# A change to a kernel

A Trainium2 kernel in Tile. Each change is traced through the code before it is run; then its result is given, and at the end why.

## The inputs

From the reference program:

~~~python
D_MODEL = 2048
BATCH = 1
SEQ = 256
DEPTH = 1
HEAD_DIM = 128
NSA_HEADS = 8
NSA_KV_HEADS = 2
NSA_GROUP = NSA_HEADS // NSA_KV_HEADS
CMP_BLOCK = 32
CMP_STRIDE = 16
CMP_HIDDEN = 256
SEL_BLOCK = 64
SEL_TOP = 8
WINDOW = 512
MLA_HEADS = 8
MLA_Q_RANK = 384
MLA_KV_RANK = 256
MLA_NOPE_DIM = 128
MLA_ROPE_DIM = 64
MLA_V_DIM = 128
ROPE_THETA = 10000.0
D_FF = 5632
Q_BLOCK = 128
EPS = 1e-6
NEG = -1e30
FORCE_SCORE = 1e4
NSA_WIDTH = NSA_HEADS * HEAD_DIM
MLA_WIDTH = MLA_HEADS * MLA_V_DIM
MIX_WIDTH = NSA_WIDTH + MLA_WIDTH
NSA_KV_WIDTH = NSA_KV_HEADS * HEAD_DIM
MLA_QK_DIM = MLA_NOPE_DIM + MLA_ROPE_DIM
IN_SPLITS = (NSA_WIDTH,) + (NSA_KV_WIDTH,) * 6 + (NSA_HEADS * 3, MLA_Q_RANK, MLA_KV_RANK, MLA_ROPE_DIM)
IN_DIM = sum(IN_SPLITS)
kernel_name = "hybrid_nsa_mla_macaron_layer"
~~~

The reference program's inputs, by name, type and shape:

~~~text
x: float32 [1, 256, 2048]
ffn1_norm: float32 [1, 2048]
ffn1_w_gate: float32 [1, 2048, 5632]
ffn1_w_up: float32 [1, 2048, 5632]
ffn1_w_down: float32 [1, 5632, 2048]
mix_norm: float32 [1, 2048]
w_in: float32 [1, 2048, 3288]
nsa_q_norm: float32 [1, 128]
nsa_k_norm: float32 [1, 3, 128]
nsa_cmp_pos_k: float32 [1, 32, 128]
nsa_cmp_w1_k: float32 [1, 4096, 256]
nsa_cmp_w2_k: float32 [1, 256, 128]
nsa_cmp_pos_v: float32 [1, 32, 128]
nsa_cmp_w1_v: float32 [1, 4096, 256]
nsa_cmp_w2_v: float32 [1, 256, 128]
mla_q_a_norm: float32 [1, 384]
mla_w_uq: float32 [1, 384, 1536]
mla_kv_a_norm: float32 [1, 256]
mla_w_ukv: float32 [1, 256, 2048]
mla_q_norm: float32 [1, 192]
mla_k_norm: float32 [1, 192]
out_norm_nsa: float32 [1, 1024]
out_norm_mla: float32 [1, 1024]
w_out: float32 [1, 2048, 2048]
ffn2_norm: float32 [1, 2048]
ffn2_w_gate: float32 [1, 2048, 5632]
ffn2_w_up: float32 [1, 2048, 5632]
ffn2_w_down: float32 [1, 5632, 2048]
~~~

## The kernel

This version passes the check below. Parts that the changes do not touch are left out, as marked.

~~~python
from contextlib import ExitStack
import numpy as np
import concourse.bass as bass
from concourse import mybir
F32 = mybir.dt.float32
F32R = mybir.dt.float32r
I32 = mybir.dt.int32
AF = mybir.ActivationFunctionType
ALU = mybir.AluOpType
PSUM = bass.MemoryType.PSUM
P = 128
T = 256
D = 2048
C = D // P
FF = 5632
NF = FF // P
CHS = (4, 6, 6, 6, 6, 6, 6, 4)
FROM = [sum(CHS[:k]) for k in range(len(CHS))]
LAST = len(CHS) - 1
NG = 4
EPS = 1e-6
BIG = -1e30
RAW, SPLIT = 4, 4
BANKS = {"acc": (0, 1, 2, 3), "s": (4, 5), "t": (6, 7), "m": (0, 1, 2, 3, 4, 5, 6), "u": (7,)}
NEVER = 1e9
TOKENS = "0g1c"
WEAVE = "abababab"
MERGE = [(m[0], int(m[1:])) for m in "q0 q1 k0 k1 p0 q2 p1 k2 p2 q3 p3 k3 p4 p5 p6 p7 p8 p9 p10 p11 p12 p13 p14 p15".split()]
PACE = 3.0
FINE = (1, 3, 5)
G_FFN1, G_MIX, G_FFN2 = 0, 16, 32
G_ONSA, G_OMLA, G_CKV, G_CQ = 48, 56, 64, 66
G_NQ, G_NK, G_MQ, G_MK = 69, 70, 73, 74
NPAR = 75
def _layout(inp):
    f = {k: np.asarray(v)[0] for k, v in inp.items()}
    o = {}
    def cols(v, n):
        return v.reshape(n, P).T
    o["x"] = f["x"].T.reshape(C, P, T).transpose(1, 0, 2)
    o["xt"] = f["x"].reshape(2, P, NG, 512).transpose(2, 1, 0, 3)
    o["par"] = np.concatenate(
        [cols(f["ffn1_norm"], 16), cols(f["mix_norm"], 16), cols(f["ffn2_norm"], 16),
# ... lines 44 to 47 left out
    for n in ("ffn1", "ffn2"):
        w = np.stack([f[f"{n}_w_gate"][:, :2 * P], f[f"{n}_w_up"][:, :2 * P]], axis=1)
        o[f"{n}_first"] = w.reshape(4, 4, P, 2, 2, P).transpose(0, 2, 1, 4, 3, 5).reshape(4, P, 4 * 4 * P)
        for m in ("gate", "up"):
            w = f[f"{n}_w_{m}"]
            o[f"{n}_{m}"] = w.reshape(C, P, NF, P).transpose(2, 1, 0, 3).reshape(NF, P, C * P)
        w = f[f"{n}_w_down"]
        b = w[:FROM[LAST] * P].reshape(FROM[LAST] // 2, 2, P, NG // 2, 2, 512)
        b = np.stack([b[:, 0, :, :, 1], b[:, 1, :, :, 0], b[:, 1, :, :, 1], b[:, 0, :, :, 0]], axis=2)
        o[f"{n}_down"] = b.transpose(0, 3, 1, 2, 4).reshape(FROM[LAST] // 2, NG // 2, P, 2048)
        b = w[FROM[LAST] * P:].reshape(CHS[LAST] // 2, 2, P, NG, 512)
        o[f"{n}_rest"] = b.transpose(0, 3, 2, 1, 4).reshape(CHS[LAST] // 2, NG, P, 1024)
    w = f["w_in"]
    def rows4(lo, hi):
        return w[:, lo:hi].reshape(4, 4, P, hi - lo).transpose(0, 2, 1, 3).reshape(4, P, 4 * (hi - lo))
# ... lines 63 to 73 left out
    o["w_ukv"] = f["mla_w_ukv"].reshape(2, P, 4, 512).transpose(2, 1, 0, 3).reshape(4, P, 2 * 512)
    o["w_out"] = f["w_out"].reshape(2, 2, 4, P, NG, 512).transpose(0, 4, 1, 3, 2, 5).reshape(2, NG, 2, P, 4 * 512)
    o["ident"] = np.eye(P, dtype=np.float32)
    o["fold"] = np.concatenate([np.eye(64), np.eye(64)]).astype(np.float32)
# ... lines 78 to 94 left out
    o["rot"] = np.concatenate([cs, cs], axis=2).reshape(2, P, 2, 64).transpose(1, 2, 0, 3)
    return {k: np.ascontiguousarray(v) for k, v in o.items()}
def _emit(tc, a, out):
    with ExitStack() as es:
        es.enter_context(tc.manual_schedule())
        _Layer(tc, a, out, es).run()
class _Engine:
    def __init__(self, layer, eng, cost, scalar=0.0):
        self.layer, self.eng, self.cost, self.scalar, self.clk = layer, eng, cost, scalar, 0.0
    def __getattr__(self, name):
        f = getattr(self.eng, name)
        def call(*args, **kw):
            r = f(*args, **kw)
            aps = [x for x in args if isinstance(x, bass.AP)]
            ins = aps[1:] + [v for k, v in kw.items() if k not in ("out", "accum_out") and isinstance(v, bass.AP)]
            out = kw["out"] if "out" in kw else aps[0]
            n = 1
# ... lines 112 to 127 left out
class _Layer:
    def __init__(self, tc, a, out, es):
        self.tc, self.nc, self.a, self.out = tc, tc.nc, a, out
        self.es = es
        self.cp = es.enter_context(tc.tile_pool(name="cp", bufs=1))
        self.wp = es.enter_context(tc.tile_pool(name="wp", bufs=1))
        self.sp = es.enter_context(tc.tile_pool(name="sp", bufs=1))
        self.ps = es.enter_context(tc.tile_pool(name="ps", bufs=1, space=PSUM))
# ... lines 136 to 141 left out
        self.V = _Engine(self, tc.nc.vector, lambda name, n: 0.07 + n * 0.00104, 0.06)
        self.G = _Engine(self, tc.nc.gpsimd, lambda name, n: 0.155 + n * (0.0004 if name == "memset" else 0.0021))
    def span(self, ap):
        step, lo = ap.ap[0][0], ap.offset
        lo = lo % step if step else lo
        return lo, lo + sum(s * (n - 1) for s, n in ap.ap[1:]) + 1
    def wrote(self, ap, t):
        d = self.times.setdefault(ap.tensor.name, {})
        d[self.span(ap)] = t
    def when(self, ap):
        lo, hi = self.span(ap)
        return max((t for (a, b), t in self.times.get(ap.tensor.name, {}).items() if a < hi and lo < b), default=0.0)
    def mark(self, key, *aps):
        self.ev[key] = max([self.pe.clk] + [self.when(x) for x in aps])
    def at(self, *keys):
        return lambda: max(self.ev.get(k, NEVER) for k in keys)
    def fresh(self, *aps):
        return max(self.when(x) for x in aps)
    def spawn(self, gen, rank=0):
        n = sum(t[2] < rank + (rank > 0) for t in self.side)
        self.side.insert(n, [0.0, gen, rank])
    def weave(self, order, **streams):
        for c in order:
            to = self.n_used + 2
            while self.n_used < to:
                yield next(streams[c])
        for g in streams.values():
            yield from g
    def go(self, dense, until=None):
        dense, hold = list(dense), 0.0
        def due(w):
            return w() if callable(w) else w
        def step(gen):
            w = next(gen, StopIteration)
            return 0.0 if w is None else w
        while dense or (self.side if until is None else until not in self.ev):
            now = self.pe.clk
            while self.half and self.when(self.half[0][1]) <= now:
                self.finish()
            while self.arrived() <= now:
                self.ahead()
            for t in self.side:
                if due(t[0]) <= now and (t[2] < 2 or self.V.clk <= now + PACE):
                    t[0] = step(t[1])
                    if t[0] is StopIteration:
                        self.side.remove(t)
                    break
            else:
                if dense and due(hold) <= now:
                    hold = step(dense[0])
                    if hold is StopIteration:
                        dense.pop(0)
                        hold = 0.0
                else:
                    self.pe.clk = min([max(due(t[0]), self.V.clk - PACE if t[2] > 1 else 0.0) for t in self.side] + ([due(hold)] if dense else [])
                                      + [self.when(x[1]) for x in self.half[:1]] + [self.arrived()])
                    assert self.pe.clk < NEVER, "nothing can go on"
    def bank(self, tag="t"):
        b = BANKS[tag][self.turns.get(tag, 0) % len(BANKS[tag])]
        self.turns[tag] = self.turns.get(tag, 0) + 1
        t = self.ps.tile([P, 512], F32, name=f"ps_{tag}", tag=f"b{b}", bufs=1)
        self.used[b] = t.tensor.name
        return t
    def leave(self, *banks):
        self.free.update(x.tensor.name for x in banks)
    def slot(self, tag="t", n=1):
        def when():
            i = self.turns.get(tag, 0)
            u = [self.used[b] for b in (BANKS[tag][(i + j) % len(BANKS[tag])] for j in range(n)) if b in self.used]
            return max([self.seen.get(x, 0.0) if x in self.free else NEVER for x in u], default=0.0)
        return when
    def mm(self, out, l, r, start, stop):
        n = 1
        for s in r.shape[1:]:
            n *= s
        self.pe_time((1 if r.dtype == F32R and n >= 256 else 4) * n, l, r, out)
        self.nc.tensor.matmul(out, l, r, start=start, stop=stop)
    def pe_time(self, cols, l, r, out):
        pe = self.pe
        pe.clk = max(pe.clk, self.when(l), self.when(r))
        tick = int(pe.clk / 3.413)
        if tick != self.tick[0]:
            self.tick = [tick, 0, tick == self.tick[0] + 1 and self.tick[1] >= 3060]
        self.tick[1] += cols
        pe.clk += cols / (2400 if self.tick[2] else 1200) + 0.0025
        self.wrote(out, pe.clk + 0.25)
    def turn(self, out, src, ident=None):
        self.pe_time(256, src, src, out)
        self.nc.tensor.transpose(out, src, self.ident if ident is None else ident)
    def mm3(self, out, L, R, start, stop):
        self.mm(out, L[0], R[0], start, False)
        self.mm(out, L[0], R[1], False, False)
        self.mm(out, L[1], R[0], False, stop)
    def mm2(self, out, L, R, start, stop):
        self.mm(out, L[0], R, start, False)
        self.mm(out[:, 0], L[1], R[:, 0], False, stop)
    def split(self, hi, lo, src, gain=None):
        if gain is None:
            self.S.copy(hi, src)
            self.V.tensor_sub(lo, src, hi.bitcast(F32))
        else:
            self.S.activation(hi, src, AF.Copy, scale=gain)
            self.V.scalar_tensor_tensor(lo, src, gain, hi.bitcast(F32), op0=ALU.mult, op1=ALU.subtract)
    def rsqrt(self, y, x, tag, scale, add):
        V, G = self.V, self.G
        v, w, t = (self.sp.tile(list(y.shape), F32, name=f"nw_{n}", tag=f"nw_{n}{tag}") for n in "vwt")
        v, w, t = (z[:y.shape[0]] for z in (v, w, t))
        V.tensor_scalar(v, x, scale, add, op0=ALU.mult, op1=ALU.add)
        V.tensor_scalar(w, x, -0.5 * scale, -0.5 * add, op0=ALU.mult, op1=ALU.add)
        V.tensor_scalar(y.bitcast(I32), v.bitcast(I32), 1, None, op0=ALU.logical_shift_right)
# ... lines 252 to 259 left out
        G.tensor_mul(v, v, t)
        G.tensor_scalar(v, v, 1.875, None, op0=ALU.add)
        G.tensor_mul(y, y, v)
    def plan(self):
        seq, way = [], 1
        for k, n in enumerate(CHS):
            gs = [("G", k, i, q) for i in range(0 if k else 2, n) for q in range(4)]
            if not k:
                seq += [("F", 0, 0, 0)] + gs
                continue
            ds = [("D", k - 1, g, j) for g in range(2)[::way] for j in range(CHS[k - 1] // 2)]
            way = -way
            for i, d in enumerate(ds):
                a, b = (len(gs) * x // len(ds) for x in (i, i + 1))
                if n >= len(ds):
                    a, b = (x // 4 * 4 for x in (a, b))
                seq.append(d)
                seq += gs[a:b]
        seq += [("L", LAST, g, q) for g in range(NG) for q in range(CHS[LAST] // 2)]
        return seq
    def weights(self):
        a = self.a
        seq, parts, at = [], [], {}
        def part(key, src, lo, n, kind=None):
            if key not in at:
                at[key] = len(seq)
                seq.append(src)
            parts.append([at[key], lo, n, False, kind])
        def tile(key, src, sizes):
            for i, n in enumerate(sizes):
                part(key, src, sum(sizes[:i]), n)
        def ffn(n):
            for what, k, i, q in self.plan():
                if what == "F":
                    for r in range(4):
                        tile((n, what, r), a[f"{n}_first"][r], [1024, 1024] if parts else [512, 512, 1024])
                elif what == "G":
                    i += FROM[k]
                    part((n, what, i, q // 2), a[f"{n}_{('gate', 'up')[q // 2]}"][i], q % 2 * 1024, 1024)
                elif what == "D":
                    src = a[f"{n}_down"][FROM[k] // 2 + q, i]
                    for kind, (lo, w) in enumerate(((0, 1024), (1024, 1024), (0, 1024), (1024, 512))):
                        part((n, what, k, i, q), src, lo, w, kind)
                else:
                    part((n, what, i, q), a[f"{n}_rest"][q, i], 0, 1024)
        def rows(x, w):
            for i in range(4):
                tile((x.tensor.name, w, i, len(seq)), x[i], [2 * w, 2 * w])
        ffn("ffn1")
        for i in range(0, 4, 2):
            for half in range(2):
                for j in range(2):
                    part(("cmp", i + j), a["w_cmp"][i + j], half * 1024, 1024)
        for x, y in (("w_sel", "w1k"), ("w_win", "w1v")):
            for n, c in enumerate(WEAVE):
                i = WEAVE[:n].count(c)
                tile((x, c, i), a[x if c == "a" else y][i], [1024, 1024])
        for m in TOKENS:
            rows(*{"c": (a["w_ckv"], 320), "g": (a["w_gcq"], 408), "0": (a["w_q"][0], 512), "1": (a["w_q"][1], 512)}[m])
        for m, i in MERGE:
            src, sizes = {"q": (a["w_uq"][i % 4], [768, 384]), "k": (a["w_ukv"][i % 4], [1024]),
                          "p": (a["w_out"][i // 8, i // 2 % 4, i % 2], [1024, 1024])}[m]
            tile(("merge", m, i), src, sizes)
        ffn("ffn2")
        self.seq = seq
        for r in range(len(seq)):
            [p for p in parts if p[0] == r][-1][3] = True
        self.width = [max(p[1] + p[2] for p in parts if p[0] == r) for r in range(len(seq))]
        self.sums = {}
        self.parts = [tuple(p) for p in parts]
        self.raw, self.done, self.before, self.half = {}, {}, {}, []
        self.n_load = self.n_split = self.n_used = 0
    def fetch(self, out, src, free=0.0):
        self.nc.sync.dma_start(out, src)
        n = 1
        for x in out.shape:
            n *= x
        self.dma = max(self.dma, max(free, self.pe.clk) + 1.5) + n * 4 / 360e3
        self.wrote(out, self.dma + 0.1)
    def place(self):
        t = self.raw[self.n_load] = self.wp.tile([P, 2048], F32, name="raw", tag="raw", bufs=RAW)
        self.n_load += 1
        return t
    def load(self, free=0.0):
        if self.n_load < len(self.seq):
            n = self.n_load
            self.fetch(self.place()[:, :self.width[n]], self.seq[n], free)
    def arrived(self):
        if self.n_split >= min(self.n_used + SPLIT, len(self.parts)):
            return NEVER
        if self.parts[self.n_split][0] not in self.raw:
            return NEVER
        return self.when(self.source(self.n_split))
    def coming(self):
        return self.parts[self.n_used][2]
    def source(self, i):
        r, lo, n, _, kind = self.parts[i]
        return (self.sums if kind in (2, 3) else self.raw)[r][:, lo:lo + n]
    def ahead(self):
        r, lo, n, last, kind = self.parts[self.n_split]
        if self.n_split in self.before:
            self.before.pop(self.n_split)()
        if kind == 0:
            b = self.raw[r].rearrange("p (a n) -> p a n", n=512)
            self.sums[r] = self.ap.tile([P, 1536], F32, name="tsum", tag="tsum")
            t = self.sums[r].rearrange("p (a n) -> p a n", n=512)
            self.V.tensor_add(t[:, 0], b[:, 0], b[:, 3])
            self.V.tensor_add(b[:, 3], b[:, 1], b[:, 3])
            self.V.tensor_add(t[:, 1], t[:, 0], b[:, 1])
            self.V.tensor_add(t[:, 2], t[:, 1], b[:, 2])
        hi_t = self.wp.tile([P, 1024], F32R, name="w_hi", tag="w_hi", bufs=SPLIT)
        lo_t = self.wp.tile([P, 1024], F32R, name="w_lo", tag="w_lo", bufs=SPLIT)
        hi, lw, raw = hi_t[:, :n], lo_t[:, :n], self.source(self.n_split)
        self.S.copy(hi, raw)
        self.done[self.n_split] = (hi, lw)
        self.half.append((self.n_split, hi, lw, raw, last))
        self.n_split += 1
    def finish(self):
        _, hi, lw, raw, last = self.half.pop(0)
        self.V.tensor_sub(lw, raw, hi.bitcast(F32))
        if last:
            self.load(self.V.clk)
    def take(self, inner):
        while self.n_split <= self.n_used:
            self.ahead()
        while self.half and self.half[0][0] <= self.n_used:
            self.finish()
        w = self.done.pop(self.n_used)
        return [t.rearrange("p (k n) -> p k n", n=inner) for t in w]
    def norm_chunk(self, h, c, gain):
        self.split(h[:, c, 0], h[:, c, 1], self.xT[c], self.par[:, gain + c:gain + c + 1])
        self.mark(("h", gain, c), h[:, c])
    def columns(self, g):
        return self.x[:, :, g * 512:g * 512 + 512]
    def norm_group(self, h, g, gain, ssq):
        x = self.columns(g)
        yield self.fresh(x)
        for i in range(0, 4, 2):
            yield self.slot()
            pt = self.bank().rearrange("p (c t) -> p c t", c=2)
            for c in range(2):
                for tb in range(2):
# ... lines 402 to 408 left out
        for tb in range(2):
            junk = self.sp.tile([P, 512], F32, name="junk", tag="junk")
            self.S.activation(junk, x[:, tb], AF.Square, accum_out=ssq[:, tb, g:g + 1])
        self.mark(("sq", g), ssq)
    def add_square(self, ssq, x):
        first = self.sum_of is not ssq
        self.sum_of = ssq
        self.n_sum = 1 if first else self.n_sum + 1
        s = ssq if first else self.ap.tile([P, T], F32, name="sqp", tag="sqp")
        self.G.tensor_mul(s, x, x)
        if not first:
            self.G.tensor_add(ssq, ssq, s)
        if self.n_sum == C:
            self.mark("sum", ssq)
    def scratch(self):
        yield lambda: 0.0 if self.n_sq < 2 else NEVER
        self.n_sq += 1
        return self.ap.tile([P, T], F32, name="sq", tag="sq", bufs=2)
    def token_norm(self, ssq, n, key):
        yield self.fresh(ssq)
        yield self.slot()
        p = self.bank()
        for tb in range(2):
            self.mm(p[:, tb:tb + 1], ssq[:, tb * P:tb * P + P], self.ones, True, True)
        rc = self.cp.tile([P, 2], F32, name="rc", tag="rc" + key)
        self.rsqrt(rc, p[:, 0:2], "b", 1.0 / n, EPS)
        self.leave(p)
        return rc
    def spread(self, key, ssq):
        if key == "f1":
            yield self.at("sum")
            self.rc = yield from self.token_norm(ssq, D, key)
        else:
            yield self.at(*(("sq", g) for g in range(NG)))
            for g in range(NG):
                self.ev.pop(("sq", g))
            yield self.fresh(ssq)
            self.rc = self.cp.tile([P, 2], F32, name="rc", tag="rc" + key)
            s = self.sp.tile([P, 2], F32, name="ss", tag="ss")
# ... lines 448 to 450 left out
        yield self.slot()
        p = self.bank()
        for tb in range(2):
            self.turn(p[:, tb * P:tb * P + P], self.rc[:, tb:tb + 1].to_broadcast([P, P]))
        r = self.ap.tile([P, T], F32, name="rb", tag="rb")
        self.S.copy(r, p[:, :T])
        self.leave(p)
        self.rb = r
        self.rq = self.cp.tile([P, 2], F32, name="rq", tag="rq")
        self.V.tensor_scalar(self.rq, self.rc, 0.25, None, op0=ALU.mult)
        self.mark("rb" + key)
    def new_h(self):
        return self.cp.tile([P, C, 2, T], F32R, name="h", tag="h")
    def new_ssq(self):
        return self.cp.tile([P, 2, NG], F32, name="ssg", tag="ssg")
    def ffn(self, ap, h, ssq, after, first):
        key, gain = ("f1", G_FFN1) if first else ("f2", G_FFN2)
        V, S = self.V, self.S
        self.ap = ap
        raw, acts, kept = {}, {}, {}
        def swish(banks, pg, pu, k, i):
            n, (j, m) = FROM[k] + i, divmod(i, 2)
            yield self.at("rb" + key, *([("act", key, n - 1)] if n else []))
            yield self.fresh(pg, pu)
            g, t = (ap.tile([P, T], F32, name=f"ff_{x}", tag=f"ff_{x}", bufs=2) for x in "gt")
            V.tensor_mul(g, pg, self.rb)
            S.activation(t, g, AF.Tanh, scale=0.5)
            yield self.fresh(t)
            V.scalar_tensor_tensor(g, t, 1.0, g, op0=ALU.add, op1=ALU.mult)
            if m == 0:
                if n:
                    yield self.at(("pair", key, n // 2 - 1))
                raw[j] = ap.tile([P, 8, P], F32, name="asum", tag="asum")
            r = raw[j]
            if k == LAST:
                dst = r[:, 2 * m:2 * m + 2]
            else:
                dst = r[:, 0:3:2] if m else r[:, 1:8:6]
            V.tensor_mul(dst, g.rearrange("p (a t) -> p a t", a=2), pu.rearrange("p (a t) -> p a t", a=2))
            self.leave(*banks)
            self.mark(("act", key, n), dst)
            if not m:
                return
            yield self.fresh(r)
            if k == LAST:
                f, r = acts[k][:, j, :, :4], r[:, :4]
            else:
                f = acts[k][:, j]
                V.tensor_sub(r[:, 3:5], r[:, 7:8].to_broadcast([P, 2, P]), r[:, 1:3])
                V.tensor_sub(r[:, 5], r[:, 1], r[:, 4])
                V.tensor_sub(r[:, 6], r[:, 0], r[:, 5])
                r = r[:, :7]
                yield self.fresh(r)
            S.copy(f[:, 0], r)
            yield self.fresh(f[:, 0])
            V.tensor_sub(f[:, 1], r, f[:, 0].bitcast(F32))
            self.mark(("form", key, k, j), f)
            self.mark(("pair", key, n // 2))
        def squares():
            ssq = ap.tile([P, T], F32, name="ssq", tag="ssq")
            for c in range(C):
                yield self.fresh(self.xT[c])
                self.add_square(ssq, self.xT[c])
            yield lambda: self.when(ssq) + 3.0
            yield from self.spread(key, ssq)
        self.spawn(squares() if first else self.spread(key, ssq))
        def room(g):
            if g not in kept:
                kept[g] = ap.tile([P, 7, 512], F32, name=f"sum{g}", tag=f"sum{g}")
            return kept[g]
        def halves(x):
            return x.rearrange("p (a n) -> p a n", a=2)
        def turnover(banks, k, g, first):
            out = room(g)
            for b, x in enumerate(banks):
                yield self.fresh(x)
                if first:
                    S.copy(out[:, b], x)
                else:
                    V.tensor_add(out[:, b], x, out[:, b])
                self.leave(x)
            self.mark(("kept", key, g), out)
            if k == LAST - 1:
                self.spawn(combine(g))
        def combine(g):
            s = room(g)
            x = self.x[:, :, g * 1024:g * 1024 + 1024].rearrange("p t (a n) -> p t a n", a=2)
            yield self.fresh(s)
            if first:
                yield self.at(("x", 2 * g), ("x", 2 * g + 1))
            V.tensor_sub(s[:, 4], s[:, 4], s[:, 0])
            yield
            V.tensor_add(s[:, 5], s[:, 5], s[:, 4])
            yield
            V.tensor_sub(s[:, 6], s[:, 6], s[:, 5])
            yield
            V.tensor_add(s[:, 4:6], s[:, 4:6], s[:, 3:4].to_broadcast([P, 2, 512]))
            yield
            V.tensor_add(s[:, 1], s[:, 0], s[:, 1])
            yield
            V.tensor_add(s[:, 0], s[:, 4], s[:, 2])
            yield
            for tb in range(2):
                V.scalar_tensor_tensor(x[:, tb], s[:, 5 * tb:5 * tb + 2], self.rq[:, tb:tb + 1], x[:, tb], op0=ALU.mult, op1=ALU.add)
                yield
            self.mark(("sum", key, g))
        def added(ps, g):
            x = self.columns(g)
            yield self.fresh(*ps)
            for tb in range(2):
                V.scalar_tensor_tensor(x[:, tb], ps[tb], self.rq[:, tb:tb + 1], x[:, tb], op0=ALU.mult, op1=ALU.add)
            self.leave(*ps)
            yield from after(g)
        def dense():
            plan = self.plan()
            ds = [x[1:3] for x in plan if x[0] == "D" and x[3] == 0]
            nxt = {a: b for a, b in zip(ds, ds[1:])}
            was = {b: a for a, b in zip(ds, ds[1:])}
            began = {next(d for d, e in zip(ds, ds[1:]) if d[1] == g and e[1] != g) for g in range(2)}
            banks, p = None, None
            for what, k, i, q in plan:
                if what == "F" or (what, i, q) == ("G", 0, 0):
                    acts[k] = ap.tile([P, 3, 2, 7, P], F32R, name="act", tag="act", bufs=2)
                if what == "F":
                    yield self.slot("acc", 4)
                    pb = [self.bank("acc")[:, :T] for _ in range(4)]
                    c = 0
                    while c < C:
                        yield self.at(*(("h", gain, x) for x in range(c, c + self.coming() // 512)))
                        w = self.take(P)
                        for j in range(w[0].shape[1] // 4):
                            for b in range(4):
                                self.mm3(pb[b], [x[:, 4 * j + b] for x in w], (h[:, c, 0], h[:, c, 1]), c == 0, c == C - 1)
                            c += 1
                            if j + 1 < w[0].shape[1] // 4:
                                yield
                        self.n_used += 1
                        yield
                    for b in range(2):
                        self.spawn(swish(pb[2 * b:2 * b + 2], pb[2 * b], pb[2 * b + 1], 0, b))
                elif what == "G":
                    if q == 0:
                        yield self.slot("u" if k else "s", 1)
                        p = self.bank("u" if k else "s")
                    m, half = divmod(q, 2)
                    w = self.take(P)
                    for c in range(8):
                        cc = half * 8 + c
                        self.mm3(halves(p)[:, m], [x[:, c] for x in w], (h[:, cc, 0], h[:, cc, 1]), cc == 0, cc == C - 1)
                        if c in FINE:
                            yield
                    self.n_used += 1
                    yield
                    if q == 3:
                        self.spawn(swish([p], halves(p)[:, 0], halves(p)[:, 1], k, i))
                elif what == "D":
                    if first and k == 0 and q == 0:
                        for g in (2 * i, 2 * i + 1):
                            self.fetch(self.columns(g), self.a["xt"][g])
                            self.mark(("x", g), self.columns(g))
                    new = q == 0 and (k == 0 or was[k, i][1] != i)
                    if new:
                        yield self.slot("m", 7)
                        banks = [self.bank("m") for _ in range(7)]
                    yield self.at(("form", key, k, q))
                    f = acts[k][:, q]
                    to = nxt.get((k, i))
                    end = q == CHS[k] // 2 - 1 and (to is None or to[1] != i)
                    for sums in (((1, 0), (6, 2)), ((0, 1), (3, 5)), ((4, 3), (5, 4)), ((2, 6),)):
                        w = self.take(512)
                        for j, (l, o) in enumerate(sums):
                            self.mm3(banks[o], (f[:, 0, l], f[:, 1, l]), [x[:, j] for x in w], new, end)
                        self.n_used += 1
                        yield
                    if end:
                        self.spawn(turnover(banks, k, i, (k, i) in began))
                else:
                    if q == 0:
                        yield self.at(("sum", key, i // 2))
                        yield self.slot("acc", 2)
                        p = [self.bank("acc"), self.bank("acc")]
                    w = self.take(512)
                    yield self.at(("form", key, k, q))
                    f = acts[k][:, q]
                    for j in range(2):
                        for tb in range(2):
                            self.mm3(p[tb], (f[:, 0, 2 * j + tb], f[:, 1, 2 * j + tb]), (w[0][:, j], w[1][:, j]),
                                     q + j == 0, q + 1 == CHS[k] // 2 and j == 1)
                            if tb + j < 2:
                                yield
                    self.n_used += 1
                    yield
                    if q + 1 == CHS[k] // 2:
                        self.spawn(added(p, i))
        self.go([dense()], "rb" + key if first else None)
    def mix(self, h, ssq, after):
        sp, a = self.sp, self.a
        V, S, G = self.V, self.S, self.G
        par = self.par
        mm, turn = self.mm, self.turn
        with self.tc.tile_pool(name="mx", bufs=1) as mx, ExitStack() as early, ExitStack() as lately:
            self.ap = mx
            pool = [mx, early.enter_context(self.tc.tile_pool(name="ea", bufs=1))]
            def const(name, shape, where=0):
                t = pool[where].tile(shape, F32, name=name, tag=name)
                self.fetch(t, a[name])
                return t
            def tile(shape, name, tag=None, bufs=1, dt=F32):
                return pool[0].tile(shape, dt, name=name, tag=tag or name, bufs=bufs)
            def brief(shape, name, tag=None, bufs=1, dt=F32):
                return pool[1].tile(shape, dt, name=name, tag=tag or name, bufs=bufs)
            def dot(out, x, n):
                junk = sp.tile([P, 512], F32, name="junk", tag="junk")[:x.shape[0]]
                V.tensor_tensor_reduce(out=junk[:, :n], in0=x, in1=x, scale=1.0, scalar=0.0,
                                       op0=ALU.mult, op1=ALU.add, accum_out=out)
# ... lines 666 to 686 left out
            def tokens(n, then):
                yield self.slot("acc", 2)
                p = [self.bank("acc"), self.bank("acc")]
                for q in range(8):
                    w = self.take(n)
# ... lines 692 to 700 left out
                    yield
                self.spawn(then(p))
            def cmp_in():
                for i in range(0, 4, 2):
                    p = []
                    for half in range(2):
                        for j in range(2):
                            if half == 0:
                                yield self.slot("acc", 1)
                                p.append(self.bank("acc").rearrange("p (a t) -> p a t", a=2))
                            yield self.at(*(("h", G_MIX, half * 8 + x) for x in range(8)))
                            w = self.take(P)
# ... lines 713 to 718 left out
                            if i + half + j == 0:
                                self.spawn(self.spread("m", ssq))
                            if half:
                                self.spawn(cmp_evict(i + j, p[j]))
                            yield
            def cmp_evict(i, p):
                yield self.at("rbm")
                t = yield from self.scratch()
                S.copy(t, p[:, 1])
                yield self.fresh(t)
                V.tensor_add(t, p[:, 0], t)
                self.leave(p)
                V.tensor_mul(ct[:, i], t, self.rb)
                self.n_sq -= 1
                self.mark(f"ct{i}")
            b = tile([P, 32, 2, 2, 32], "bsp", "mha", dt=F32R)
            blocks = b.rearrange("p j a g n -> p j (a g n)")
            def clear():
                yield self.at("rbm")
                G.memset(b.bitcast(F32), 0.0)
                self.mark("zero", b)
            self.spawn(clear())
            def windows(kv):
                yield self.at(f"ct{2 * kv}", f"ct{2 * kv + 1}", "zero")
                f = brief([P, 2, 32, 15], "blk", bufs=2)
                for g in range(2):
                    row = ct[:, 2 * kv + g]
                    win = bass.AP(tensor=row.tensor, offset=row.offset, ap=[row.ap[0], [1, 32], [16, 15]])
                    V.tensor_add(f[:, g], win, pos[:, kv][:, :, None].to_broadcast([P, 32, 15]))
                if kv:
# ... lines 749 to 755 left out
            def hidden(kv):
                yield self.at(f"blk{kv}")
                yield self.slot("s")
                p = self.bank("s")[:, :256]
                for q in range(8):
                    w = self.take(256)
# ... lines 762 to 770 left out
                if kv == 0:
                    self.mark("hk")
                self.spawn((finish_v if kv else finish_k)(e))
            def gelu(e):
                yield self.fresh(e)
                yield self.slot()
                pt = self.bank()[:, :P].rearrange("p (b n) -> p b n", b=2)
                for b in range(2):
                    mm(pt[:, b], e[:, b * P:b * P + P], fold, True, True)
# ... lines 780 to 792 left out
            def finish_k(e):
                hk = yield from gelu(e)
                yield self.slot()
                pk = self.bank()[:64, :P]
                for b in range(2):
                    mm(pk, hk[:, b], w2[0][:, b], b == 0, b == 1)
# ... lines 799 to 810 left out
                yield self.slot()
                pt = self.bank()[:, :64]
                turn(pt, kc[:64], self.ident[:64, :64])
                V.tensor_scalar(kcT.rearrange("p g n -> p (g n)"), pt, par[:, G_NK:G_NK + 1], None, op0=ALU.mult)
                self.leave(pt)
                self.mark("kcT", kcT)
            def finish_v(e):
# ... lines 818 to 821 left out
                yield self.slot()
                pv = self.bank()[:, :256].rearrange("p (g d) -> p g d", g=2)
                for g in range(2):
                    for b in range(2):
# ... lines 826 to 832 left out
            def keys(m):
                def then(p):
# ... lines 835 to 858 left out
                    for i in range(2):
                        yield self.fresh(ktok[i])
                        yield self.slot()
                        pt = self.bank().rearrange("p (g t) -> p g t", g=2)
                        for tb in range(2):
                            for g in range(2):
# ... lines 865 to 870 left out
            def waiting(shape):
                n = len(wait)
                wait.append(None)
                yield self.at("late", *([f"left{n - 3}"] if n > 2 else []))
                return n, brief([P] + shape, "wait", bufs=3)
            def latent(i, x, n, b0):
# ... lines 877 to 885 left out
                for b in range(k):
                    yield self.fresh(x[:, :, b])
                    yield self.slot()
                    pt = self.bank()
                    for tb in range(2):
                        turn(pt[:, tb * P:tb * P + P], x[:, tb, b])
# ... lines 892 to 896 left out
            def latent_q(p):
# ... lines 898 to 904 left out
                self.leave(*p)
                self.spawn(latent(1, t, n, 2))
                yield self.fresh(gate)
                V.tensor_scalar(gate, gate, 1.0, None, op0=ALU.add)
# ... lines 909 to 911 left out
            def latent_kv(p):
# ... lines 913 to 918 left out
                self.leave(*p)
                self.spawn(latent(0, t, n, 0))
                yield self.fresh(krope)
                for tb in range(2):
# ... lines 923 to 925 left out
            def queries(g):
                def then(p):
# ... lines 928 to 943 left out
                    for i in range(0, 4, 2):
                        yield self.slot()
                        pt = self.bank().rearrange("p (h t) -> p h t", h=2)
                        for j in range(2):
                            for tb in range(2):
# ... lines 949 to 955 left out
            def up_q(i):
                yield self.at("cT1", "late")
                yield self.slot("acc", 2)
                p = yield from self.up(cT, 2, 3, 384)
                self.spawn(up_q_end(i, p))
            def up_k(i):
                yield self.at("cT0")
                yield self.slot("acc", 2)
                p = yield from self.up(cT, 0, 2, 512)
                self.spawn(up_k_end(i, p))
            def arrays():
                if not mla:
                    m = self.cp.tile([P, 32, T], F32, name="mla", tag="h")
                    mla["v"] = m[:, 0:8].rearrange("p (a h) (b d) -> p a (h b) d", a=2, b=2)
                    mla["kT"], mla["qT"], mla["kr"], mla["qr"] = m[:, 8:16], m[:, 16:24], m[:, 24:28], m[:, 28:32]
            def up_turn(src, rope, i, dst, dst_r, g):
                pt = self.bank().rearrange("p (h t) -> p h t", h=2)
                for j in range(2):
                    for tb in range(2):
# ... lines 975 to 978 left out
                yield self.slot()
                pt = self.bank()[:, :T]
                for tb in range(2):
                    turn(pt[:, tb * P:tb * P + P], rope[:, tb].rearrange("p h d -> p (h d)"))
# ... lines 983 to 985 left out
            def up_q_end(i, p):
                arrays()
                ss = brief([P, 2, 2], "mss", bufs=8)
                rs = brief([P, 2, 2], "mrs", bufs=8)
                n, t = yield from waiting([2, 3, P])
                qs = t.rearrange("p a b d -> p a (b d)").rearrange("p a (h d) -> p a h d", h=2)
                for tb in range(2):
                    S.copy(qs[:, tb], p[tb][:, :384].rearrange("p (h d) -> p h d", h=2))
                self.leave(*p)
                self.spawn(up_q_rest(i, n, qs, ss, rs), 2)
            def up_q_rest(i, n, qs, ss, rs):
                yield self.fresh(qs)
# ... lines 998 to 1013 left out
            def up_k_end(i, p):
                ss = brief([P, 2, 2], "mss", bufs=8)
                rs = brief([P, 2, 2], "mrs", bufs=8)
                kv = [x.rearrange("p (h m d) -> p h m d", h=2, m=2) for x in p]
                n, t = yield from waiting([2, 3, P])
                ks = t[:, :, :2]
                for tb in range(2):
                    S.copy(ks[:, tb], kv[tb][:, :, 0])
                    S.copy(mla["v"][:, tb, 2 * i:2 * i + 2], kv[tb][:, :, 1])
                self.leave(*p)
                self.spawn(up_k_rest(i, n, ks, ss, rs), 2)
            def up_k_rest(i, n, ks, ss, rs):
                yield self.at("kr")
# ... lines 1027 to 1046 left out
            def rows(m):
                return tokens(*{"c": (320, latent_kv), "g": (408, latent_q), "0": (512, queries(0)), "1": (512, queries(1))}[m])
            self.spawn(windows(0))
            self.spawn(windows(1))
            self.go([cmp_in(), self.weave(WEAVE, a=tokens(512, keys(0)), b=hidden(0)), self.weave(WEAVE, a=tokens(512, keys(1)), b=hidden(1)),
                     rows(TOKENS[0])], "vcR")
            early.close()
            pool[1] = lately.enter_context(self.tc.tile_pool(name="la", bufs=1))
            self.mark("late")
            oss = [mx.tile([P, T], F32, name=f"oss{i}", tag=f"oss{i}") for i in range(2)]
            HALF = ((0, 128), (128, 256))
# ... lines 1058 to 1086 left out
            def soft(e, z, m, mode, lo, n, tb, s, bias):
                V.tensor_tensor_reduce(out=e[:, lo:lo + n], in0=s, in1=bias[:, lo:lo + n], scale=-1.0, scalar=3e38,
                                       op0=ALU.add, op1=ALU.min, accum_out=m[:, tb, mode:mode + 1])
                S.activation(e[:, lo:lo + n], e[:, lo:lo + n], AF.Exp, scale=-1.0, bias=m[:, tb, mode:mode + 1],
                             accum_out=z[:, tb, mode:mode + 1])
            def flip(e):
                yield self.slot()
                pt = self.bank()[:, :384]
                for i in range(3):
                    turn(pt[:, i * P:i * P + P], e[:, i * P:i * P + P])
                w = brief([P, 384], "p_t", bufs=4)
                S.copy(w, pt)
                self.leave(pt)
                return w
            def weigh(po, w, v, first, last):
                mm(po, v(0), w[:, :T], first, False)
                mm(po[:, P:], v(1), w[:, T:], False, last)
            def gather(po, kb, gain, ss, first):
                mh = mhs[kb // 8][:, kb % 8]
                S.activation(mh[:, 0], po, AF.Copy, scale=par[:, gain:gain + 1])
                s = ss
                if not first:
                    s = mx.tile([P, T], F32, name="sq", tag="sq", bufs=2)
                S.activation(s, po, AF.Square)
                V.scalar_tensor_tensor(mh[:, 1], po, par[:, gain:gain + 1], mh[:, 0].bitcast(F32),
                                       op0=ALU.mult, op1=ALU.subtract)
                self.leave(po)
                if not first:
                    V.tensor_add(ss, ss, s)
            biases = {}
            def bias(hd):
                if hd <= 8:
                    biases[hd] = t = brief([P, 384], "bias", bufs=2)
                    self.fetch(t, a["alibi"][hd] if hd < 8 else a["mask"])
# ... lines 1121 to 1162 left out
            def mla_head(hd):
                i, j = divmod(hd, 2)
                H = hd + 8
# ... lines 1166 to 1199 left out
            def out_norm(half):
                yield self.at(f"o{8 * half + 7}")
                ro[half] = yield from self.token_norm(oss[half], 1024, f"o{half}")
                self.mark(f"ro{half}", ro[half])
# ... lines 1204 to 1225 left out
            def projected(half, g, ps):
                yield self.at(f"ro{half}")
                yield self.fresh(ro[half], *ps)
                x = self.columns(g)
                for tb in range(2):
                    V.scalar_tensor_tensor(x[:, tb], ps[tb], ro[half][:, tb:tb + 1], x[:, tb], op0=ALU.mult, op1=ALU.add)
                self.leave(*ps)
                if half == 1:
                    yield from after(g)
# ... lines 1235 to 1246 left out
            self.go([rows(m) for m in TOKENS[1:]]
                    + [{"q": up_q, "k": up_k, "p": project}[m](i) for m, i in MERGE], "late")
    def up(self, cT, b0, nb, n):
        p = [self.bank("acc"), self.bank("acc")]
        b = 0
# ... lines 1252 to 1264 left out
    def rope(self, out, src, gain, rot, tile, heads):
        V = self.V
        sh = [P, 2, heads, 64]
        g = tile(sh, "ro_g")
        c = tile(sh, "ro_c")
        V.tensor_mul(g, src, gain[:, None, None, :].to_broadcast(sh))
        V.tensor_mul(c, g, rot[:, 0][:, :, None, :].to_broadcast(sh))
        V.tensor_mul(g, g, rot[:, 1][:, :, None, :].to_broadcast(sh))
        V.tensor_sub(out[:, :, :, :32], c[:, :, :, :32], g[:, :, :, 32:])
        V.tensor_add(out[:, :, :, 32:], c[:, :, :, 32:], g[:, :, :, :32])
    def run(self):
        nc, a = self.nc, self.a
        self.weights()
        self.x = self.cp.tile([P, 2, D], F32, name="x")
        self.par = self.cp.tile([P, NPAR], F32, name="par")
        self.ident = self.cp.tile([P, P], F32, name="ident")
        self.ones = self.cp.tile([P, 1], F32, name="ones")
# ... lines 1282 to 1286 left out
        for n, name in enumerate(ph):
            nxt = {}
            def after(g, nxt=nxt, n=n):
                if n + 1 < len(ph):
                    if not nxt:
                        nxt["h"], nxt["ssq"] = self.new_h(), self.new_ssq()
                    yield from self.norm_group(nxt["h"], g, gains[ph[n + 1]], nxt["ssq"])
                else:
                    x = self.columns(g)
                    for tb in range(2):
                        nc.sync.dma_start(self.out[g, :, tb], x[:, tb])
            if name == "mix":
                self.mix(h, ssq, after)
            else:
                with self.tc.tile_pool(name="act", bufs=1) as ap:
# ... lines 1302 to 1306 left out
    def begin(self, ap, h, gain):
        a = self.a
        xT = [ap.tile([P, 14, T], F32, name=f"sum{g}", tag=f"sum{g}") for g in range(2)]
# ... lines 1310 to 1319 left out
            def norm(x=x):
                for i in x:
                    self.norm_chunk(h, i, gain)
# ... lines 1323 to 1325 left out
def kernel(**inputs):
# ... lines 1327 to 1331 left out
    aps = {k: nc.dram_tensor(f"in_{k}", v.shape, mybir.dt.from_np(v.dtype), kind="ExternalInput").ap()
           for k, v in arrays.items()}
    out = nc.dram_tensor("out_0_dram", (NG, P, 2, 512), F32, kind="ExternalOutput").ap()
# ... lines 1335 to 1340 left out
~~~

## The check

Each version is built for the chip and then run in the instruction-level simulator with its race detector on. The run must end, and the outputs must be finite and agree with the reference within bounds. A version can fail by a data race, a semaphore race, a deadlock, NaN or inf, wrong values, a read of memory that it has not written, or a refusal by the build. The simulator fills memory that was never written with NaN and refuses most reads of bytes that still belong to an earlier tile. Tile gives a tile its slot at its first write; tiles of one tag take their slots in the order in which the code first writes them, while other ready work may be reordered; a deadlock over slots is found when the kernel is built. The race detector takes semaphore waits and drains, with what follows from them, as order. Queue order serves between TensorE's matmuls and transposes, except in the row-tile case below; on another engine it does not order a compute instruction's write after an earlier compute instruction's read, whatever the distance. It also counts as data races, when nothing orders them, two engines on one PSUM bank and 32-partition quadrant, reads included; two matmuls from different row tiles of one tiling mode into one bank and quadrant; and two Pool instructions in which different Q7 cores both read or both write the same 16 partitions, the cores being counted from each operand's start partition. A wait on an engine's compute instruction covers its earlier compute instructions. Most reads of SBUF or PSUM bytes last written under another tensor's name are refused, padding included.

## Change 1, to the kernel above

~~~diff
--- before.py
+++ after.py
@@ -14,13 +14,13 @@
 C = D // P
 FF = 5632
 NF = FF // P
-CHS = (4, 6, 6, 6, 6, 6, 6, 4)
+CHS = (6, 6, 6, 6, 6, 6, 4, 4)
 FROM = [sum(CHS[:k]) for k in range(len(CHS))]
 LAST = len(CHS) - 1
 NG = 4
 EPS = 1e-6
 BIG = -1e30
-RAW, SPLIT = 4, 4
+RAW, SPLIT = 3, 5
 BANKS = {"acc": (0, 1, 2, 3), "s": (4, 5), "t": (6, 7), "m": (0, 1, 2, 3, 4, 5, 6), "u": (7,)}
 NEVER = 1e9
 TOKENS = "0g1c"
@@ -275,7 +275,7 @@
                     a, b = (x // 4 * 4 for x in (a, b))
                 seq.append(d)
                 seq += gs[a:b]
-        seq += [("L", LAST, g, q) for g in range(NG) for q in range(CHS[LAST] // 2)]
+        seq += [("L", LAST, 2 * g + i, q) for g in range(NG // 2) for q in range(CHS[LAST] // 2) for i in range(2)]
         return seq
     def weights(self):
         a = self.a
@@ -359,14 +359,20 @@
         r, lo, n, last, kind = self.parts[self.n_split]
         if self.n_split in self.before:
             self.before.pop(self.n_split)()
-        if kind == 0:
+        if kind is not None:
             b = self.raw[r].rearrange("p (a n) -> p a n", n=512)
-            self.sums[r] = self.ap.tile([P, 1536], F32, name="tsum", tag="tsum")
+            if kind == 0:
+                while any(self.parts[x[0]][4] is not None for x in self.half):
+                    self.finish()
+                self.sums[r] = self.ap.tile([P, 1536], F32, name="tsum", tag="tsum")
             t = self.sums[r].rearrange("p (a n) -> p a n", n=512)
-            self.V.tensor_add(t[:, 0], b[:, 0], b[:, 3])
-            self.V.tensor_add(b[:, 3], b[:, 1], b[:, 3])
-            self.V.tensor_add(t[:, 1], t[:, 0], b[:, 1])
-            self.V.tensor_add(t[:, 2], t[:, 1], b[:, 2])
+            if kind == 0:
+                self.V.tensor_add(t[:, 0], b[:, 0], b[:, 3])
+                self.V.tensor_add(b[:, 3], b[:, 1], b[:, 3])
+            elif kind == 1:
+                self.V.tensor_add(t[:, 1], t[:, 0], b[:, 1])
+            elif kind == 2:
+                self.V.tensor_add(t[:, 2], t[:, 1], b[:, 2])
         hi_t = self.wp.tile([P, 1024], F32R, name="w_hi", tag="w_hi", bufs=SPLIT)
         lo_t = self.wp.tile([P, 1024], F32R, name="w_lo", tag="w_lo", bufs=SPLIT)
         hi, lw, raw = hi_t[:, :n], lo_t[:, :n], self.source(self.n_split)
@@ -470,17 +476,19 @@
         raw, acts, kept = {}, {}, {}
         def swish(banks, pg, pu, k, i):
             n, (j, m) = FROM[k] + i, divmod(i, 2)
-            yield self.at("rb" + key, *([("act", key, n - 1)] if n else []))
-            yield self.fresh(pg, pu)
+            yield self.at("rb" + key, *([("act", key, n - 2)] if n > 1 else []))
+            yield self.fresh(pg)
             g, t = (ap.tile([P, T], F32, name=f"ff_{x}", tag=f"ff_{x}", bufs=2) for x in "gt")
             V.tensor_mul(g, pg, self.rb)
             S.activation(t, g, AF.Tanh, scale=0.5)
             yield self.fresh(t)
             V.scalar_tensor_tensor(g, t, 1.0, g, op0=ALU.add, op1=ALU.mult)
+            yield self.at(("up", key, n), *([("act", key, n - 1)] if n else []))
             if m == 0:
                 if n:
                     yield self.at(("pair", key, n // 2 - 1))
                 raw[j] = ap.tile([P, 8, P], F32, name="asum", tag="asum")
+            yield self.fresh(pu)
             r = raw[j]
             if k == LAST:
                 dst = r[:, 2 * m:2 * m + 2]
@@ -522,7 +530,7 @@
             return x.rearrange("p (a n) -> p a n", a=2)
         def turnover(banks, k, g, first):
             out = room(g)
-            for b, x in enumerate(banks):
+            for b, x in banks.items():
                 yield self.fresh(x)
                 if first:
                     S.copy(out[:, b], x)
@@ -531,7 +539,7 @@
                 self.leave(x)
             self.mark(("kept", key, g), out)
             if k == LAST - 1:
-                self.spawn(combine(g))
+                self.spawn(combine(g), 3)
         def combine(g):
             s = room(g)
             x = self.x[:, :, g * 1024:g * 1024 + 1024].rearrange("p t (a n) -> p t a n", a=2)
@@ -556,6 +564,7 @@
             self.mark(("sum", key, g))
         def added(ps, g):
             x = self.columns(g)
+            yield self.at(("sum", key, g // 2))
             yield self.fresh(*ps)
             for tb in range(2):
                 V.scalar_tensor_tensor(x[:, tb], ps[tb], self.rq[:, tb:tb + 1], x[:, tb], op0=ALU.mult, op1=ALU.add)
@@ -567,7 +576,7 @@
             nxt = {a: b for a, b in zip(ds, ds[1:])}
             was = {b: a for a, b in zip(ds, ds[1:])}
             began = {next(d for d, e in zip(ds, ds[1:]) if d[1] == g and e[1] != g) for g in range(2)}
-            banks, p = None, None
+            banks, p, last = None, None, {}
             for what, k, i, q in plan:
                 if what == "F" or (what, i, q) == ("G", 0, 0):
                     acts[k] = ap.tile([P, 3, 2, 7, P], F32R, name="act", tag="act", bufs=2)
@@ -587,6 +596,7 @@
                         self.n_used += 1
                         yield
                     for b in range(2):
+                        self.mark(("up", key, b))
                         self.spawn(swish(pb[2 * b:2 * b + 2], pb[2 * b], pb[2 * b + 1], 0, b))
                 elif what == "G":
                     if q == 0:
@@ -601,8 +611,10 @@
                             yield
                     self.n_used += 1
                     yield
+                    if q == 1:
+                        self.spawn(swish([p], halves(p)[:, 0], halves(p)[:, 1], k, i))
                     if q == 3:
-                        self.spawn(swish([p], halves(p)[:, 0], halves(p)[:, 1], k, i))
+                        self.mark(("up", key, FROM[k] + i))
                 elif what == "D":
                     if first and k == 0 and q == 0:
                         for g in (2 * i, 2 * i + 1):
@@ -610,25 +622,28 @@
                             self.mark(("x", g), self.columns(g))
                     new = q == 0 and (k == 0 or was[k, i][1] != i)
                     if new:
-                        yield self.slot("m", 7)
-                        banks = [self.bank("m") for _ in range(7)]
+                        banks = {}
                     yield self.at(("form", key, k, q))
                     f = acts[k][:, q]
                     to = nxt.get((k, i))
                     end = q == CHS[k] // 2 - 1 and (to is None or to[1] != i)
                     for sums in (((1, 0), (6, 2)), ((0, 1), (3, 5)), ((4, 3), (5, 4)), ((2, 6),)):
+                        if new:
+                            for l, o in sums:
+                                yield self.slot("m", 1)
+                                banks[o] = self.bank("m")
                         w = self.take(512)
                         for j, (l, o) in enumerate(sums):
                             self.mm3(banks[o], (f[:, 0, l], f[:, 1, l]), [x[:, j] for x in w], new, end)
                         self.n_used += 1
                         yield
                     if end:
-                        self.spawn(turnover(banks, k, i, (k, i) in began))
+                        self.spawn(turnover(banks, k, i, (k, i) in began), 2)
                 else:
                     if q == 0:
-                        yield self.at(("sum", key, i // 2))
                         yield self.slot("acc", 2)
-                        p = [self.bank("acc"), self.bank("acc")]
+                        last[i] = [self.bank("acc"), self.bank("acc")]
+                    p = last[i]
                     w = self.take(512)
                     yield self.at(("form", key, k, q))
                     f = acts[k][:, q]
@@ -642,7 +657,9 @@
                     yield
                     if q + 1 == CHS[k] // 2:
                         self.spawn(added(p, i))
-        self.go([dense()], "rb" + key if first else None)
+        def through():
+            yield self.at(("sum", key, 0), ("sum", key, 1))
+        self.go([dense(), through()], "rb" + key if first else None)
     def mix(self, h, ssq, after):
         sp, a = self.sp, self.a
         V, S, G = self.V, self.S, self.G
~~~

### Trace

1. The hunks, in order.
- `CHS` becomes (6,6,6,6,6,6,4,4), which touches `FROM`, the plan and the chunks of the `act` tiles before the last. `RAW, SPLIT` become 3, 5 (tags `raw`, `w_hi`, `w_lo`).
- The `L` plan alternates two column groups for each q.
- `ahead` spreads the four `tsum` additions over kinds 0, 1 and 2, and flushes `half` before a new `tsum`.
- `swish` starts at q==1, waits for act n-2, and later for `up` and act n-1 (tags `ff_g`, `ff_t`, `asum`, bank 7).
- `turnover` walks a dict at rank 2. `combine` gets rank 3. `added` waits for `sum`.
- `up` marks are added. `D` takes its `m` banks one at a time. `L` keeps its banks in `last`. `through` closes the dense list.

2. Chunks. The sum is 6·6+4+4 = 44 = NF. FROM is 0,6,12,18,24,30,36,40, so `FROM[LAST]` stays 40 and `CHS[LAST]` stays 4. The `_down` and `_rest` reshapes therefore hold. An `act` tile has three pair places, which is enough for six.
- k=1: `len(ds)` is 6 and `gs` is 24, so four G parts follow each D.
- k=6: n=4 < 6 and the cuts are 0,2,5,8,10,13,16, so a G raw can be split around a D.
- k=7: four D parts with four G parts each.

3. Space. `raw` is 8 KiB per slot, and `w_hi` and `w_lo` are 4 KiB each per slot. Old: 4·8+4·8 = 64 KiB. New: 3·8+5·8 = 64 KiB. There is no growth.

4. Can `take` meet a raw tile that is not loaded? Each `finish` with `last` loads one more, so n_load is the finished raws plus the first fill (in `begin` and `run`, partly left out). At a cut such as 5 in k=6, G raw r has one part used, then D raw r+1 runs, then r's second part. Two raws are open and three are held. When r+1 finishes, one more is loaded; its space comes from r+1, or from r, whose remaining split needs only data already loaded. No cycle forms. The `cmp` parts open two raws at once, also under three.

5. `w_hi` slots. `arrived` allows `n_split < n_used + 5`, so part n_used+4 at most is split; five slots back is part n_used-1, whose matmuls are already written in the code. This closes.

6. `tsum`. Kind 0 writes t0=b0+b3, then b3=b1+b3. Kind 1 writes t1=t0+b1. Kind 2 writes t2=t1+b2 and then splits t0,t1. Kind 3 splits t2. Each piece exists before its read, and `b[:, 3]` is replaced before kind 1 splits `[1024:2048]`. The values equal the old ones. The raw tile's last read is kind 2's add of b2, before kind 3's `last` loads a successor.

7. Can a new `tsum` (one slot) be written while an old split is still to be written on the same VectorE queue? In k=6, D is followed by only two G parts, so the next kind 0 is index base+6, reachable at n_used = base+2 with kinds 2 and 3 perhaps in `half`. The line `while any(self.parts[x[0]][4] is not None for x in self.half): self.finish()` writes those subtractions first. The ScalarE copies were written in their own `ahead`. Closed.

8. Early gate read. For a G part, pg and pu are halves of one bank, and `V.tensor_mul(g, pg, self.rb)` now falls among the matmuls of pu. The Trainium skill's page "PSUM — Partial Sum Buffer" makes a TensorE write and a VectorE read in one bank and quadrant a collision even in disjoint columns. Is it ordered? Both halves belong to one tile `p`, and Tile serializes a same-bank pair of two engines within a tensor: the read waits for earlier matmuls, and later matmuls wait for the read. pu's `start` clears bits, not data, and pg's accumulation has ended at q==1. This costs time only.

9. `up`. For F it is marked for n=0 and 1 just before each spawn; for G, at q==3 with `FROM[k] + i`. Every n from 0 to 43 is marked. `yield self.fresh(pu)` precedes the read of pu.

10. Two `ff_g` slots. Rank-0 spawns go to the front, so swish 1 stands before swish 0 and may write its g first. After act 0, swish 2, if already spawned, stands before swish 1 and may write the third g while g1 is live. Is a slot free? act 0 is marked after g0's last read, so g0 is released; Tile allocates from a free pool, so g2 takes that slot. Only a rigid rotation would make g2 wait for g1, whose read follows on the same queue. This is a residual risk. Both t tiles have had their last read by then.

11. `asum` has one slot. n even waits for `("pair", key, n // 2 - 1)`, marked after the last subtraction that reads the old tile. n odd waits for act n-1, so `raw[j]` exists. Closed.

12. k=0 now has four G parts on banks 4 and 5. i=4 waits for swish 2 to leave its bank; swish 2 needs `rb`, which uses banks 6 and 7 and nothing from dense. The wait ends.

13. `m` banks. The o values run 0,2,1,5,3,4,6: seven distinct banks taken on the first D of a run, with `new` true for each bank's first matmul. `banks = {}` rebinds, so an older turnover keeps its own dict, and `out[:, b]` uses the key o. A middle trip: (0,1) and (1,1) share one set, ending at (1,1), which is in `began`. The last are (6,0) and (6,1), which spawn combine. A new run can hold all seven only after the old turnover has left all seven. Turnover waits for nothing from dense, and the rank-2 gate is covered by `self.V.clk - PACE` in the clock step.

14. `L`. Groups 0 and 1 hold acc banks 0 to 3 with q=0,0,1,1; groups 2 and 3 wait until `added` leaves those banks. `added` waits for `("sum", key, g // 2)`, so combine's write of x comes first. `_rest` is still indexed `[q, i]`, matching the key.

15. Pool end. combine reads `sum{g}` in the `act` pool, which closes after `ffn`. `through` waits for both sums, and those marks follow combine's last write. A late `added` uses PSUM, x and `self.rq`; the next `spread` replaces `rq` only after all four `sq` marks, which follow `added`.

16. Weighing. No fault was found on the printed lines. The riskiest new access is the gate read in the bank that TensorE is filling, closed by Tile's same-bank order on the one tile `p`. Next are the `ff_g` order, closed by the act n-2 wait with free-pool slots, and the left-out first fill of raw tiles. The forecast is a pass.

Verdict before the run: it passes the check (chance of passing: 80 in 100).

### Result

The version passed the check. It also gave the right result on a Trainium2 chip.

## Why change 1 passed

A near version deadlocked:

~~~text
DeadlockException: Deadlock detected!
Tile ff_g_543 (needed by I-545, InstTensorTensor from kernel.py::107) is waiting for a slot of tag 'ff_g' (without tag= or offset=, a tile's tag is its name) of pool 'act' (bufs=2); all of that tag's slots are held by ff_g_514, ff_g_518.
Tile raw_564 (needed by I-565, InstDMACopy from kernel.py::333) is waiting for a slot of tag 'raw' (without tag= or offset=, a tile's tag is its name) of pool 'wp' (bufs=4); all of that tag's slots are held by raw_304, raw_351, raw_397, raw_477.
If the tiles on a line above must be live at the same time, raise bufs= for their tag or give some of them another tag.
  line 1344, in kernel: with tile.TileContext(nc) as tc:
~~~

From that version to this one (the hunks that bear on the fault; 12 others are left out):

~~~diff
--- before.py
+++ after.py
@@ -475,5 +477,5 @@
         def swish(banks, pg, pu, k, i):
             n, (j, m) = FROM[k] + i, divmod(i, 2)
-            yield self.at("rb" + key)
+            yield self.at("rb" + key, *([("act", key, n - 2)] if n > 1 else []))
             yield self.fresh(pg)
             g, t = (ap.tile([P, T], F32, name=f"ff_{x}", tag=f"ff_{x}", bufs=2) for x in "gt")
~~~

The place that could most easily break is tag `ff_g` with its two slots. `swish` now starts at q==1 and holds its `g` across `yield self.at(("up", key, n), *([("act", key, n - 1)] if n else []))`. Spawns of rank 0 go to the front of `self.side`, so a later swish can write its `g` first.

The new first wait, `("act", key, n - 2)`, keeps this right. Each act is marked only after the previous one, so swish n starts with acts 0 to n-2 done and `g` n-2 read for the last time. Only `g` n-1 and n can be live, and swish n-1 never needs swish n.

The near version waited only for `"rb" + key`. Its message shows `ff_g_543` waiting while `ff_g_514` and `ff_g_518` hold both slots. Likely their last reads are written behind the blocked VectorE instruction; the message does not print which n. The `raw_564` wait is likely a consequence, its slots being freed by work behind the blocked VectorE instruction.

The kernel before the change waited for act n-1 before taking `g`, so one was live at a time. The rule comes from the code (`bufs=2`) and the message. The near version built no program, so nothing reached a chip; the passing one gave the right result there.

The trace in hindsight. Step 10 decided it: it named the `ff_g` write order and the release of `g` 0 by act 0; step 16 named the act n-2 wait. The pass settles its "residual risk" for this build.

False or unsupported steps:
- Step 10, "Both t tiles have had their last read by then": this is more than the waits give. Act n-2 guarantees it only for `t` n-2; `t` n-1 may still be unread, and the other slot suffices.
- Step 6, "The raw tile's last read is kind 2's add of b2": kind 1's `V.tensor_sub(lw, raw, hi.bitcast(F32))` also reads the raw tile and can be written later, in `finish`. The order of `half` still puts it before kind 3's load.
- Step 12, "four G parts": four G columns, i=2 to 5, of four parts each, so 16. Step 2's "four D parts" for k=7 has the same slip: they are four D entries of the plan, of four parts each.

Step 4 rested on the left-out first fill of raw tiles.

To carry over. When a coroutine is started earlier and then holds a tile across a wait on its predecessor, check that its starting wait admits no more live holders than the tag has slots, including when later-spawned coroutines run first.
